# A change to a kernel

A Trainium2 kernel in raw Bass. Each change is traced through the code before it is run; then its result is given, and at the end why.

## The inputs

From the reference program:

~~~python
D_MODEL = 1024
BATCH = 1
SEQ = 2048
DEPTH = 2
CHUNK = 64
N_A_LAYERS = DEPTH // 2
N_B_LAYERS = DEPTH - N_A_LAYERS
RET_HEADS = 4
RET_QK_DIM = D_MODEL // RET_HEADS
RET_V_DIM = 2 * RET_QK_DIM
RET_WIDTH = RET_HEADS * RET_V_DIM
SWA_HEADS = 16
SWA_KV_HEADS = 2
SWA_GROUP = SWA_HEADS // SWA_KV_HEADS
SWA_HEAD_DIM = 64
SWA_WIDTH = SWA_HEADS * SWA_HEAD_DIM
WINDOW = 128
WINDOW_CHUNKS = WINDOW // CHUNK
ROPE_THETA = 10000.0
EPS = 1e-6
NEG_INF = -1e30
kernel_name = "yoco_retention_swa_sink_hybrid"
_drawn_inputs = setup_inputs
def setup_inputs(seed: int = 0) -> dict:
    key = jax.random.key(seed)
    ks = jax.random.split(key, 12)
    f32 = jnp.float32
    x = jax.random.normal(ks[0], (BATCH, SEQ, D_MODEL), f32)
    ret_norm = 1.0 + 0.02 * jax.random.normal(ks[1], (N_A_LAYERS, D_MODEL), f32)
    ret_w_in = jax.random.normal(ks[2], (N_A_LAYERS, D_MODEL, 2 * D_MODEL + 2 * RET_WIDTH), f32) * D_MODEL ** -0.5
    ret_w_out = jax.random.normal(ks[3], (N_A_LAYERS, RET_WIDTH, D_MODEL), f32) * RET_WIDTH ** -0.5
    kv_norm = 1.0 + 0.02 * jax.random.normal(ks[4], (D_MODEL,), f32)
    w_kv = jax.random.normal(ks[5], (D_MODEL, 2 * SWA_KV_HEADS * SWA_HEAD_DIM), f32) * D_MODEL ** -0.5
    swa_norm = 1.0 + 0.02 * jax.random.normal(ks[6], (N_B_LAYERS, D_MODEL), f32)
    swa_w_in = jax.random.normal(ks[7], (N_B_LAYERS, D_MODEL, 2 * SWA_WIDTH), f32) * D_MODEL ** -0.5
    swa_sinks = 2.0 + jax.random.normal(ks[8], (N_B_LAYERS, SWA_HEADS), f32)
    swa_w_out = jax.random.normal(ks[9], (N_B_LAYERS, SWA_WIDTH, D_MODEL), f32) * SWA_WIDTH ** -0.5
    final_norm = 1.0 + 0.02 * jax.random.normal(ks[10], (D_MODEL,), f32)
    return {"x": x, "ret_norm": ret_norm, "ret_w_in": ret_w_in, "ret_w_out": ret_w_out,
            "kv_norm": kv_norm, "w_kv": w_kv, "swa_norm": swa_norm, "swa_w_in": swa_w_in,
            "swa_sinks": swa_sinks, "swa_w_out": swa_w_out, "final_norm": final_norm}
def setup_inputs(seed=0):
    import zlib
    import numpy as np
    out = dict(_drawn_inputs(seed))
    spreads = {}
    factors = {'kv_norm': 8.0, 'swa_norm': 8.0, 'swa_sinks': 8.0, 'final_norm': 2.923}
    for name, (base, spread) in spreads.items():
        noise = np.random.default_rng([zlib.crc32(name.encode()), seed]).standard_normal(out[name].shape)
        drawn = base * np.exp(spread * noise) if base else spread * noise
        out[name] = __import__('jax').numpy.asarray(drawn.astype(out[name].dtype))
    for name, factor in factors.items():
        out[name] = (out[name] * factor).astype(out[name].dtype)
    return out
~~~

## The kernel

This version passes the check below. Parts that the changes do not touch are left out, as marked.

~~~python
from contextlib import ExitStack
import numpy as np
import concourse.bass as bass
from concourse import mybir
F32 = mybir.dt.float32
F32R = mybir.dt.float32r
I32 = mybir.dt.int32
ALU = mybir.AluOpType
ACT = mybir.ActivationFunctionType
AX_X = mybir.AxisListType.X
P = 128
SEQ, D = 2048, 1024
BT = 512
BLOCKS = SEQ // BT
TT = BT // P
KT = D // P
HEADS, DK, DV = 4, 256, 512
RC = 256
SH, SKV, SD = 16, 2, 64
# ... lines 20 to 26 stand in the diff
POST_CHUNKS = 14
KV, Q0, Q1, O0 = 0, 1, 5, 10
GATE_CHUNK = [3, 3, 4, 4, 7, 7, 8, 9]
HALF_CHUNKS = (8, 9)
# ... lines 31 to 33 left out
    def __init__(self, sem, head=0, post=0, unit=1, credit=0):
        self.sem, self.head, self.post = sem, head, post
        self.unit, self.credit = unit, credit
        self.total = HEADS * head + post
class Place:
    def __init__(self, section, b=0, h=None):
        self.section, self.b, self.h = section, b, h
    def __call__(self, c, n):
        if self.section == "start":
            return n * c.unit
        base = c.credit + n
        if self.section == "post":
            base += HEADS * c.head
        assert base > 0
        value = self.b * (c.total * c.unit) + base * c.unit
        if self.section == "head" and c.head:
            value = value + self.h * (c.head * c.unit)
        return value
def build(nc, x, x_t, stream, rope_a, rope_b, mask, ident, ret_cols, gains, sinks, fnorm, out):
    with ExitStack() as ctx:
        def sb(name, shape, dt=F32):
            return ctx.enter_context(nc.sbuf_tensor(name, shape, dt))
        def count(name, **kw):
            return Count(ctx.enter_context(nc.semaphore(name)), **kw)
        ps = ctx.enter_context(nc.psum_tensor("ps", [P, 8, 512], F32))
# ... lines 59 to 63 left out
        hres = sb("hres", [P, TT, D])
        xhi = sb("xhi", [P, KT, BT], F32R)
        xlo = sb("xlo", [P, KT, BT], F32R)
        state = sb("state", [P, HEADS * 2 * DV])
        kwin = sb("kwin", [P, SKV, 10, CH])
        vwin = sb("vwin", [P, 2, 2, TT, P], F32R)
        idt = sb("idt", [P, P])
        ones = sb("ones", [P, P])
        cosa = sb("cosa", [P, 2, BT])
        cosb = sb("cosb", [P, 2, TT * 32])
        tri = sb("tri", [P, 2 * RC])
        rcol = sb("rcol", [P, HEADS * 16])
# ... lines 76 to 89 stand in the diff
        ov2 = sb("ov2", [P, 4])
        ors = sb("ors", [P, 4])
# ... lines 92 to 107 left out
        vhl = [fr[:, 6144 + i * 2048:6144 + (i + 1) * 2048].rearrange("p (t e) -> p t e", t=TT) for i in range(2)]
# ... lines 109 to 112 left out
        ff = sb("ff", [P, 10240])
        rot = ff[:, 0:1024].rearrange("p (d t) -> p d t", d=2)
        sinp = ff[:, 1024:2048].rearrange("p (d t) -> p d t", d=2)
        on = ff[:, 0:2048].rearrange("p (t e) -> p t e", t=TT)
        sg = ff[:, 2048:4096].rearrange("p (t e) -> p t e", t=TT)
# ... lines 118 to 122 left out
        rrow = cosa[:, 0, :]
        rdiag = ff[:, 8704:9216].rearrange("p (t k) -> p t k", t=TT)
        qrot = ff[:, 9216:9728]
        qsin = ff[:, 9728:10240]
# ... lines 127 to 138 stand in the diff
        w_stored = [count(f"w_stored{i}", head=4, post=7, unit=16) for i in range(2)]
        w_used = count("w_used", head=8, post=14, credit=2)
        ropes_loaded = count("ropes_loaded", post=2, unit=16, credit=2)
        x_loaded = count("x_loaded", post=1, unit=16, credit=1)
# ... lines 143 to 161 stand in the diff
        rrow_mm = count("inverse_rms_row", post=1)
# ... lines 163 to 170 left out
        v_hi = count("v_hi", head=4)
        v_lo = count("v_lo", head=4)
# ... lines 173 to 189 left out
        o_rstd = count("o_rstd", head=1)
# ... lines 191 to 194 left out
        g_silu = count("g_silu", head=4)
# ... lines 196 to 214 left out
        q2_tr = count("q_transposed", post=8)
        q2_out = count("q_stored", post=8)
        g2_mm = count("gate_tile", post=3)
        g2_scaled = count("gate_scaled", post=8)
        g2_silu = count("gate_silu", post=8)
        qk = count("qk", post=16)
# ... lines 221 to 238 left out
        h2_add = count("h_added_window", post=8, credit=5)
# ... lines 240 to 246 stand in the diff
            return [w[c % 2].rearrange("p (k n) -> p k n", k=kt) for w in (whi, wlo)]
        def chunk_gain(n):
            c = n - HEADS * HEAD_CHUNKS
            if c < 0 or c >= O0:
                return None
            if c == KV:
                return 1, 0, KT, CHUNK
            if c in (Q0, Q0 + 1, Q1, Q1 + 1):
                return 2, 4 * ((c - Q0) % 2), 4, CHUNK
# ... lines 256 to 264 stand in the diff
                post = n - HEADS * HEAD_CHUNKS
                row = n - (post > HALF_CHUNKS[0])
                first = CHUNK // 2 if post == HALF_CHUNKS[1] else 0
                return stream[row * P:(row + 1) * P, first:first + width(n)]
            def store_chunk(n):
# ... lines 270 to 280 stand in the diff
            for i in range(2):
                sp.wait_ge(w_stored[i].sem, 16 * (BLOCK_CHUNKS // 2))
            def load_split(at, c, src, width):
                sp.wait_ge(w_used.sem, at(w_used, c - 1))
                sp.dma_start(whl[c % 2][:, :, 0:width].bitcast(F32), src).then_inc(w_ready[c % 2].sem, 16)
            with sp.Fori(1, BLOCKS) as b:
# ... lines 287 to 291 left out
                for c in range(POST_CHUNKS):
                    n = HEADS * HEAD_CHUNKS + c
                    load_split(at, c, split_w[n * P:(n + 1) * P, :, 0:width(n)], width(n))
        @block.gpsimd
        def _(pool):
            for n, c in enumerate(credited):
                pool.memset(junk[:, n:n + 1], 0.0).then_inc(c.sem, c.credit * c.unit)
            pool.memset(junk[:, len(credited):len(credited) + 1], 0.0).then_inc(inits.sem, 1)
# ... lines 300 to 313 stand in the diff
                if n >= 2:
                    pool.wait_ge(w_stored[n % 2].sem, 16 * (n // 2))
                if chunk_gain(n) is None:
                    ins = pool.tensor_scalar(whi[n % 2], raw[n % 2][:, :], 1.0, 1.0, ALU.mult, ALU.mult)
                else:
                    norm, first_kt, kts, width = chunk_gain(n)
                    hi, src = [v[:, 0:width].rearrange("p (k n) -> p k n", k=kts) for v in (whi[n % 2], raw[n % 2])]
                    for k in range(kts):
# ... lines 322 to 344 stand in the diff
                pe.matmul(dst, lhs[0], rhs[0], start=start, stop=False)
                pe.matmul(dst, lhs[0], rhs[1], start=False, stop=False)
                return pe.matmul(dst, lhs[1], rhs[0], start=False, stop=stop)
            def over_tokens(t, bank, c, width, xs, first_kt, kts, start, stop):
                w = chunk_view(c, kts)
                for k in range(kts):
                    tok = slice(t * P, (t + 1) * P)
                    mm = three(ps[:, bank, 0:width], [v[:, first_kt + k, tok] for v in xs],
                               [v[:, k, 0:width] for v in w], start and k == 0, stop and k == kts - 1)
                return mm
# ... lines 355 to 390 stand in the diff
                            pe.wait_ge(rope_mul.sem, at(rope_mul, t + 2))
                        mm = over_tokens(t, t, 2, DV, xs, 0, 4, True, False)
                    mm.then_inc(w_used.sem, 1)
                    pe.wait_ge(rope_rot.sem, at(rope_rot, 4))
                    pe.wait_ge(h_add.sem, at(h_add, 0))
                    pe.wait_ge(h2_add.sem, at(h2_add, 0))
# ... lines 397 to 469 left out
                    for n in range(2):
                        w_wait(at, 7 + n - 1)
                        w = chunk_view(6 + n, 4)
                        for t in range(TT):
                            pe.wait_ge(yt_lo.sem, at(yt_lo, t + 1))
                            for e in range(4):
                                mm = three(ps[:, 4 * n + t, :], [v[:, e, t * P:(t + 1) * P] for v in ythl],
                                           [v[:, e, :] for v in w], e == 0, e == 3)
# ... lines 478 to 483 stand in the diff
                    if k == 4:
# ... lines 485 to 632 left out
                for n in range(2):
# ... lines 634 to 653 stand in the diff
                act.dma_start(xt[:, 4 * i:4 * i + 4, :],
                              x_t[bass.ds(blk * P, P), i * 4 * BT:(i + 1) * 4 * BT].rearrange("p (k t) -> p k t", k=4)
                              ).then_inc(xt_loaded[i].sem, 16)
            def load_ropes(blk):
                act.dma_start(cosa[:, :, :], rope_a[bass.ds(blk * P, P), :].rearrange("p (a t) -> p a t", a=2)).then_inc(ropes_loaded.sem, 16)
# ... lines 659 to 689 stand in the diff
                    act.wait_ge(rope_rot.sem, at(rope_rot, 2))
                    act.activation(qhl[0], rot, ACT.Copy).then_inc(q_hi.sem, 1)
                    act.wait_ge(rope_rot.sem, at(rope_rot, 4))
                    act.activation(khl[0], krot, ACT.Copy).then_inc(k_hi.sem, 1)
                    act.wait_ge(a_new.sem, at(a_new, 0))
                    act.sem_inc(passed, 1)
                    act.activation(rhl[0].rearrange("p d e -> p (d e)"), st, ACT.Copy, scale=col(12)).then_inc(r_hi.sem, 1)
                    act.wait_ge(kt_mm.sem, at(kt_mm, 1))
                    act.activation(kthl[0].rearrange("p t d -> p (t d)"), ps[:, 6:8, :].rearrange("p a c -> p (a c)"),
                                   ACT.Copy).then_inc(kt_hi.sem, 1)
                    act.wait_ge(s_mm.sem, at(s_mm, 2))
# ... lines 701 to 717 stand in the diff
                                       ACT.Copy).then_inc(yt_hi.sem, 1)
# ... lines 719 to 722 left out
                    for t in range(TT):
                        if t < 3:
# ... lines 725 to 731 stand in the diff
                if first:
# ... lines 733 to 746 stand in the diff
                for t in range(TT):
                    act.activation(vwin[:, 0, 1, t, :], ps[:, t, P:2 * P], ACT.Copy, scale=rstd[:, t:t + 1]).then_inc(v2_hi.sem, 1)
# ... lines 749 to 772 left out
                for s in range(18):
# ... lines 774 to 792 left out
                    if s in (10, 11):
                        if s == 10:
                            act.wait_ge(y2.sem, at(y2, 16))
# ... lines 796 to 872 stand in the diff
                if chunk_gain(n) is None:
                    ins = dve.tensor_tensor(wlo[n % 2], raw[n % 2][:, :], whi[n % 2].bitcast(F32), ALU.subtract)
                else:
                    norm, first_kt, kts, width = chunk_gain(n)
                    lo, hi, src = [v[:, 0:width].rearrange("p (k n) -> p k n", k=kts) for v in (wlo[n % 2], whi[n % 2], raw[n % 2])]
                    for k in range(kts):
# ... lines 879 to 901 stand in the diff
                    r_flat = [r.rearrange("p d e -> p (d e)") for r in rhl]
                    def rope(n, dst):
                        both = [P, 2, BT]
                        dve.tensor_tensor(rot, ps[:, 2 * n:2 * n + 2, :], cosa[:, 0:1, :].broadcast_to(both), ALU.mult).then_inc(rope_mul.sem, 1)
                        dve.tensor_tensor(sinp, ps[:, 2 * n:2 * n + 2, :], cosa[:, 1:2, :].broadcast_to(both), ALU.mult).then_inc(rope_mul.sem, 1)
# ... lines 907 to 913 stand in the diff
                    dve.wait_ge(q_hi.sem, at(q_hi, 1))
                    less_hi(qhl[1], rot, qhl[0], q_lo)
                    if first:
# ... lines 917 to 923 left out
                    dve.wait_ge(r_hi.sem, at(r_hi, 1))
# ... lines 925 to 930 stand in the diff
                    for c in range(2):
                        dve.wait_ge(s_mm.sem, at(s_mm, c + 1))
                        dve.tensor_tensor(smask[:, c, :], ps[:, 4 + c, :], tri[:, :], ALU.mult).then_inc(s_masked.sem, 1)
# ... lines 934 to 938 left out
                    if first:
# ... lines 940 to 946 stand in the diff
                        dve.scalar_tensor_tensor(st, st, col(12), ps[:, 2 * c:2 * c + 2, :].rearrange("p d e -> p (d e)"),
                                                 ALU.mult, ALU.add).then_inc(a_new.sem, times)
# ... lines 949 to 982 left out
                    def add_to_h(n, t):
# ... lines 984 to 987 left out
                        cols = hres[:, t, n * 512:(n + 1) * 512]
# ... lines 989 to 994 stand in the diff
# ... lines 995 to 1010 left out
                if first:
# ... lines 1012 to 1018 stand in the diff
                dve.tensor_copy(vwin[SD:P, :, 0, 0, :], vwin[SD:P, :, 1, 3, :].bitcast(F32)).then_inc(v_carry.sem, 1)
                for k in range(KT):
                    dve.wait_ge(x_hi.sem, at(x_hi, k + 1))
# ... lines 1022 to 1028 stand in the diff
                spread(rstd, rdiag_done)
# ... lines 1030 to 1158 left out
                for f in range(4, 8):
                    dve.tensor_tensor(sgt[:, f, :], held[:, f - 4, :], sgt[:, f, :], ALU.mult).then_inc(y2_gated.sem, 1)
                for f in range(4, 8):
                    split_y(f)
# ... lines 1163 to 1169 stand in the diff
                    else:
# ... lines 1171 to 1197 stand in the diff
            one_block(BLOCKS - 1, False, True)
# ... lines 1199 to 1209 left out
    mask = (k * P + j <= i).astype(np.float32).reshape(P, 2 * RC)
    cols = np.zeros((P, HEADS, 16))
# ... lines 1212 to 1228 left out
        for base in (2 * D, 2 * D + HEADS * DV):
# ... lines 1230 to 1242 left out
    gains = np.stack([v.reshape(KT, P).T for v in (inputs["ret_norm"][0], inputs["kv_norm"], inputs["swa_norm"][0])], axis=1)
    s = inputs["swa_sinks"][0].reshape(SKV, 2, 2, 2).transpose(3, 1, 2, 0).reshape(2, 1, 8)
    sinks = np.broadcast_to(s, (2, CH, 8)).reshape(P, 2, 4)
# ... lines 1246 to 1262 left out
~~~

## The check

Each version is built for the chip and then run in the instruction-level simulator with its race detector on. The run must end, and the outputs must be finite and agree with the reference within bounds. A version can fail by a data race, a semaphore race, a deadlock, NaN or inf, wrong values, a read of memory that it has not written, or a refusal by the build. The simulator fills memory that was never written with NaN and refuses most reads of bytes that still belong to an earlier tile.

## Change 1, to the kernel above

~~~diff
--- before.py
+++ after.py
@@ -20,7 +20,7 @@
 CH = 64
 NCH = BT // CH
 EPS = 1e-6
-RSQRT_STEPS = 15
+X_ORDER = (4, 5, 6, 7, 0, 1, 2, 3)
 NEG = -1e30
 CHUNK = 2048
 HEAD_CHUNKS = 8
@@ -76,14 +76,15 @@
         gain = sb("gain", [P, 3, KT])
         sink = sb("sink", [P, 2, 4])
         nprev = sb("nprev", [P, 1])
-        mhalf = sb("mhalf", [P, 4])
+        mhalf = sb("mhalf", [P, 16])
         ssq = sb("ssq", [P, 4])
         rstd = sb("rstd", [P, 4])
         ms = sb("ms", [P, 4])
-        nwa = sb("nwa", [P, 4])
-        xms = sb("xms", [P, 4])
+        xssq = sb("xssq", [P, 16])
+        xms = sb("xms", [P, 16])
+        xall = sb("xall", [P, 16])
         xrstd = sb("xrstd", [P, 4])
-        nwb = sb("nwb", [P, 4])
+        vcol = sb("vcol", [P, HEADS, 4])
         bst = sb("bst", [P, TT, 6])
         mv = sb("mv", [P, TT, 2])
         ov = sb("ov", [P, 4])
@@ -127,12 +128,11 @@
         fn = ff[:, 9216:10240]
         xt = ff[:, 0:4096].rearrange("p (k t) -> p k t", k=KT)
         held = ff[:, 0:2048].rearrange("p (f t) -> p f t", f=4)
-        sqacc = ff[:, 8192:8704]
-        xrow = sqacc
-        sqtmp = ff[:, 9216:10240].rearrange("p (a t) -> p a t", a=2)
-        squares = ff[:, 0:4096].rearrange("p (t d) -> p t d", t=TT)
+        squares = ff[:, 4096:8192].rearrange("p (t d) -> p t d", t=TT)
+        xtok = ff[:, 6144:10240].rearrange("p (t d) -> p t d", t=TT)
         consts = count("consts_loaded")
         inits = count("memory_initialised")
+        gain_loaded = count("gains_loaded")
         w_loaded = [count(f"w_loaded{i}", head=4, post=7, unit=16) for i in range(2)]
         w_hi = count("w_hi", head=8, post=14)
         w_ready = [count(f"w_ready{i}", head=4, post=7, unit=16) for i in range(2)]
@@ -143,19 +143,20 @@
         out_stored = count("out_stored", post=4, unit=16, credit=1)
         fn_loaded = count("fn_loaded", post=1, unit=16)
         xt_loaded = [count(f"xt_loaded{i}", post=1, unit=16, credit=1) for i in range(2)]
-        sq_done = count("x_squares", post=8, credit=8)
-        sq_added = count("x_squares_added", post=7, credit=7)
-        ss_mm = count("x_square_sums", post=1, credit=1)
-        xms_done = count("x_mean_squares", post=1, credit=1)
-        xrstd_done = count("x_inverse_rms", post=1, credit=1)
+        xsq_sum = count("x_square_sums", post=1)
+        xtok_loaded = count("x_rows_loaded", post=1, unit=16)
+        xms_done = count("x_mean_squares", post=1)
+        xrstd_done = count("x_inverse_rms", post=1)
         xdiag_done = count("x_inverse_rms_spread", post=1, credit=1)
         xrow_mm = count("x_inverse_rms_row", post=1, credit=1)
-        xrow_done = count("x_inverse_rms_row_stored", post=1, credit=1)
-        xn_done = count("x_normed", post=8, credit=8)
+        ropes_scaled = count("ropes_scaled", post=1, credit=1)
+        vcol_step = count("x_inverse_rms_chosen", post=1, credit=1)
+        vcol_done = count("v_scales", post=1, credit=1)
         x_hi = count("x_hi", post=16, credit=8)
         x_lo = count("x_lo", post=16, credit=8)
         sq_sum = count("sq_sum", post=8)
-        rsqrt_step = count("rsqrt_step", post=2 * RSQRT_STEPS)
+        ms_done = count("mean_squares", post=2)
+        rstd_done = count("inverse_rms", post=2)
         ht_done = count("h_transposed", post=8)
         cosb_scaled = count("cosb_scaled", post=1)
         rdiag_done = count("inverse_rms_spread", post=1)
@@ -240,7 +241,7 @@
         fin = count("final_normed", post=4)
         nprev_set = count("nprev_set", post=1, credit=1)
         credited = [w_used, out_stored, a_new, o_mm, h_add, h2_add, nprev_set]
-        INITS, CONSTS = 7, 5
+        INITS, CONSTS = 7, 4
         passed = ctx.enter_context(nc.semaphore("waits_passed"))
         block = ctx.enter_context(nc.Block())
         def chunk_view(c, kt):
@@ -256,9 +257,7 @@
             return 2, 0, KT, CHUNK // 2 if c in HALF_CHUNKS else CHUNK
         @block.sync
         def _(sp):
-            for dst, src in ((idt[:, :], ident), (tri[:, :], mask), (rcol[:, :], ret_cols),
-                             (gain[:, :, :], gains), (sink[:, :, :], sinks)):
-                sp.dma_start(dst, src).then_inc(consts.sem, 16)
+            sp.dma_start(gain[:, :, :], gains).then_inc(gain_loaded.sem, 16)
             def width(n):
                 return CHUNK // 2 if n - HEADS * HEAD_CHUNKS in HALF_CHUNKS else CHUNK
             def raw_source(n):
@@ -270,11 +269,13 @@
                 sp.wait_ge(w_ready[n % 2].sem, 16 * (n // 2 + 1))
                 sp.dma_start(split_w[n * P:(n + 1) * P, :, 0:width(n)],
                              whl[n % 2][:, :, 0:width(n)].bitcast(F32)).then_inc(w_stored[n % 2].sem, 16)
-            sp.wait_ge(inits.sem, 1)
             for n in range(BLOCK_CHUNKS):
                 if n >= 2:
                     sp.wait_ge(w_ready[n % 2].sem, 16 * (n // 2))
                 sp.dma_start(raw[n % 2][:, 0:width(n)], raw_source(n)).then_inc(w_loaded[n % 2].sem, 16)
+                if n == 0:
+                    for dst, src in ((idt[:, :], ident), (rcol[:, :], ret_cols), (tri[:, :], mask), (sink[:, :, :], sinks)):
+                        sp.dma_start(dst, src).then_inc(consts.sem, 16)
                 if n >= 1:
                     store_chunk(n - 1)
             store_chunk(BLOCK_CHUNKS - 1)
@@ -300,14 +301,15 @@
             pool.memset(mhalf[:, :], -0.5).then_inc(inits.sem, 1)
             pool.memset(ones[:, :], 1.0).then_inc(inits.sem, 1)
             pool.memset(nprev[:, :], NEG).then_inc(inits.sem, 1)
-            pool.memset(state[:, :], 0.0).then_inc(inits.sem, 1)
-            pool.memset(kwin[:, :, :, :], 0.0).then_inc(inits.sem, 1)
-            pool.memset(vwin[:, :, :, :, :].bitcast(F32), 0.0).then_inc(inits.sem, 1)
-            pool.wait_ge(inits.sem, INITS)
-            pool.wait_ge(consts.sem, 16 * CONSTS)
-            def x_root(at):
-                pool.wait_ge(xms_done.sem, at(xms_done, 1))
-                pool.tensor_tensor(xrstd[:, :], xms[:, :], mhalf[:, :], ALU.pow).then_inc(xrstd_done.sem, 1)
+            pool.wait_ge(inits.sem, 4)
+            pool.wait_ge(gain_loaded.sem, 16)
+            def x_root(n):
+                cols = slice(4, 16) if n else slice(0, 4)
+                pool.wait_ge(xms_done.sem, n + 1)
+                pool.tensor_tensor(xall[:, cols], xms[:, cols], mhalf[:, cols], ALU.pow).then_inc(xrstd_done.sem, 1)
+            def h_root(at, n):
+                pool.wait_ge(ms_done.sem, at(ms_done, n))
+                pool.tensor_tensor(rstd[:, :], ms[:, :], mhalf[:, 0:4], ALU.pow).then_inc(rstd_done.sem, 1)
             def round_chunk(n):
                 pool.wait_ge(w_loaded[n % 2].sem, 16 * (n // 2 + 1))
                 pool.wait_ge(w_used.sem, n + 1)
@@ -322,23 +324,37 @@
                         ins = pool.tensor_scalar(hi[:, k, :], src[:, k, :], gain[:, norm, first_kt + k:first_kt + k + 1], 1.0, ALU.mult, ALU.mult)
                 ins.then_inc(w_hi.sem, 1)
             round_chunk(0)
-            x_root(Place("start"))
+            pool.memset(vwin[:, :, :, :, :].bitcast(F32), 0.0).then_inc(inits.sem, 1)
             def o_root(at):
                 pool.wait_ge(o_var.sem, at(o_var, 1))
-                pool.tensor_tensor(ors[:, :], ov2[:, :], mhalf[:, :], ALU.pow).then_inc(o_rstd.sem, 1)
+                pool.tensor_tensor(ors[:, :], ov2[:, :], mhalf[:, 0:4], ALU.pow).then_inc(o_rstd.sem, 1)
             for h in range(HEADS):
                 for c in range(HEAD_CHUNKS):
                     if h > 0 or c > 0:
                         round_chunk(h * HEAD_CHUNKS + c)
+                    if h == 0 and c == 1:
+                        x_root(0)
+                    if h == 3 and c == 6:
+                        x_root(1)
                     if c == 5:
                         o_root(Place("head", 0, h))
             for c in range(POST_CHUNKS):
                 round_chunk(HEADS * HEAD_CHUNKS + c)
-            x_root(Place("post", 0))
-            with pool.Fori(1, BLOCKS) as b:
+                if c == Q0:
+                    h_root(Place("post", 0), 1)
+            h_root(Place("post", 0), 2)
+            with pool.Fori(1, BLOCKS - 1) as b:
                 with pool.Fori(0, HEADS) as h:
                     o_root(Place("head", b, h))
-                x_root(Place("post", b))
+                h_root(Place("post", b), 1)
+                h_root(Place("post", b), 2)
+            with pool.Fori(0, HEADS) as h:
+                o_root(Place("head", BLOCKS - 1, h))
+            at = Place("post", BLOCKS - 1)
+            h_root(at, 1)
+            for t in range(TT):
+                pool.wait_ge(ms_done.sem, at(ms_done, 2 + t))
+                pool.tensor_tensor(rstd[:, t:t + 1], ms[:, t:t + 1], mhalf[:, 0:1], ALU.pow).then_inc(rstd_done.sem, 1)
         @block.tensor
         def _(pe):
             def three(dst, lhs, rhs, start, stop):
@@ -355,36 +371,32 @@
             xs = [xhi, xlo]
             def w_wait(at, c):
                 pe.wait_ge(w_ready[c % 2].sem, at(w_ready[c % 2], c // 2 + 1))
-            def next_square_sums(at):
-                pe.wait_ge(sq_added.sem, at(sq_added, 7))
-                for t in range(TT):
-                    mm = pe.matmul(ps[:, 0, t:t + 1], sqacc[:, t * P:(t + 1) * P], ones[:, 0:1], start=True, stop=True)
-                mm.then_inc(ss_mm.sem, 1)
-            def next_rms_row(at):
+            def next_rms_row(at, bank):
                 pe.wait_ge(xdiag_done.sem, at(xdiag_done, 1))
                 for t in range(TT):
-                    mm = pe.matmul(ps[:, 0, t * P:(t + 1) * P], rdiag[:, t, :], idt[:, :], start=True, stop=True)
+                    mm = pe.matmul(ps[:, bank, t * P:(t + 1) * P], rdiag[:, t, :], idt[:, :], start=True, stop=True)
                 mm.then_inc(xrow_mm.sem, 1)
-            pe.wait_ge(consts.sem, 16 * CONSTS)
-            pe.wait_ge(inits.sem, INITS)
-            next_square_sums(Place("start"))
-            next_rms_row(Place("start"))
             def one_block(b, first, last):
-                with pe.Fori(0, HEADS) as h:
+                def one_head(h, begin=False):
                     at = Place("head", b, h)
                     pe.wait_ge(h_add.sem, at(h_add, -4))
                     pe.wait_ge(h2_add.sem, at(h2_add, -4))
-                    pe.wait_ge(xrow_done.sem, at(xrow_done, 0))
+                    if not begin:
+                        pe.wait_ge(ropes_scaled.sem, at(ropes_scaled, 0))
                     for c in (0, 1):
                         w_wait(at, c)
                         w = chunk_view(c, KT)
-                        for k in range(KT):
+                        for n, k in enumerate(X_ORDER):
                             if c == 0:
-                                pe.wait_ge(x_lo.sem, at(x_lo, k + 1 - KT))
+                                pe.wait_ge(x_lo.sem, at(x_lo, n + 1 - KT))
                             for f in range(2):
                                 mm = three(ps[:, 2 * c + f, :], [v[:, k, f * P:(f + 1) * P] for v in w],
-                                           [v[:, k, :] for v in xs], k == 0, k == KT - 1)
+                                           [v[:, k, :] for v in xs], n == 0, n == KT - 1)
                         mm.then_inc(w_used.sem, 1)
+                        if begin and c == 0:
+                            pe.wait_ge(consts.sem, 16 * CONSTS)
+                            pe.wait_ge(inits.sem, INITS)
+                            next_rms_row(Place("start"), 4)
                     w_wait(at, 3 - 1)
                     for t in range(TT):
                         if t % 2 == 0:
@@ -478,6 +490,10 @@
                             mm.then_inc(out_mm.sem if t < 3 else w_used.sem, 1)
                             if n == 0 and t == 0:
                                 transpose_y(3)
+                if first:
+                    one_head(0, True)
+                with pe.Fori(1 if first else 0, HEADS) as h:
+                    one_head(h)
                 at = Place("post", b)
                 pe.wait_ge(h_add.sem, at(h_add, -4))
                 for k in range(KT):
@@ -634,20 +650,18 @@
                     w_wait(at, O0 + 3 + n - 1)
                     for t in range(TT):
                         window_out(n, 1, t)
-                        if n == 0 and t == 1:
+                        if n == 0 and t == 3 and not last:
                             pe.wait_ge(h2_add.sem, at(h2_add, 1))
-                            next_square_sums(at)
-                        if n == 0 and t == 3:
-                            next_rms_row(at)
+                            next_rms_row(at, 0)
             one_block(0, True, False)
             with pe.Fori(1, BLOCKS - 1) as b:
                 one_block(b, False, False)
             one_block(BLOCKS - 1, False, True)
         @block.scalar
         def _(act):
-            def square_sums(at, first):
-                for t in range(TT):
-                    if first == 4:
+            def square_sums(at, final):
+                for t in range(TT):
+                    if final:
                         act.wait_ge(h2_add.sem, at(h2_add, 5 + t))
                     act.activation(squares[:, t, :], hres[:, t, :], ACT.Square, accum_out=ssq[:, t:t + 1]).then_inc(sq_sum.sem, 1)
             def load_xt(i, blk):
@@ -659,31 +673,38 @@
                 act.dma_start(cosb[:, :, :], rope_b[bass.ds(blk * P, P), :].rearrange("p (a t) -> p a t", a=2)).then_inc(ropes_loaded.sem, 16)
             def load_x(blk):
                 act.dma_start(hres[:, :, :], x[bass.ds(blk * BT, BT), :].rearrange("(t p) d -> p t d", p=P)).then_inc(x_loaded.sem, 16)
-            def next_squares(at):
-                for n in range(KT):
-                    k = (n + 4) % KT
-                    if k % 4 == 0:
-                        act.wait_ge(xt_loaded[k // 4].sem, at(xt_loaded[k // 4], 1))
-                    if n >= 3:
-                        act.wait_ge(sq_added.sem, at(sq_added, n - 2))
-                    dst = sqacc if n == 0 else sqtmp[:, n % 2, :]
-                    act.activation(dst, xt[:, k, :], ACT.Square).then_inc(sq_done.sem, 1)
-            def next_hi(at):
-                for k in range(KT):
-                    act.wait_ge(xn_done.sem, at(xn_done, k + 1))
+            def next_hi(at, half):
+                act.wait_ge(xt_loaded[half].sem, at(xt_loaded[half], 1))
+                for k in range(4 * half, 4 * half + 4):
                     act.activation(xhi[:, k, :], xt[:, k, :], ACT.Copy, scale=gain[:, 0, k:k + 1]).then_inc(x_hi.sem, 1)
+            def load_rows(blk):
+                act.dma_start(xtok, x[blk * BT:(blk + 1) * BT, :].rearrange("(t p) d -> p t d", p=P)).then_inc(xtok_loaded.sem, 16)
+            def row_squares(blk):
+                act.wait_ge(xtok_loaded.sem, 16 * blk)
+                for t in range(TT):
+                    ins = act.activation(xtok[:, t, :], xtok[:, t, :], ACT.Square, accum_out=xssq[:, 4 * blk + t:4 * blk + t + 1])
+                ins.then_inc(xsq_sum.sem, 1)
             load_xt(1, 0)
             load_xt(0, 0)
-            next_squares(Place("start"))
+            load_x(0)
             load_ropes(0)
-            load_x(0)
+            load_rows(1)
+            act.wait_ge(gain_loaded.sem, 16)
+            next_hi(Place("start"), 1)
+            next_hi(Place("start"), 0)
+            act.wait_ge(x_loaded.sem, 16 * 2)
+            for t in range(TT):
+                ins = act.activation(ps[:, 6:8, :].rearrange("p a c -> p (a c)"), hres[:, t, :], ACT.Square, accum_out=xssq[:, t:t + 1])
+            ins.then_inc(xsq_sum.sem, 1)
             act.wait_ge(consts.sem, 16 * CONSTS)
             act.wait_ge(inits.sem, INITS)
-            next_hi(Place("start"))
+            def store_out(blk):
+                for t in range(TT):
+                    act.wait_ge(fin.sem, Place("post", blk)(fin, t + 1))
+                    act.dma_start(out[bass.ds(blk * BT + t * P, P), :], hres[:, t, :]).then_inc(out_stored.sem, 16)
             def one_block(b, first, last):
-                def one_head(h):
+                def one_head(h, seam=False):
                     at = Place("head", b, h)
-                    n0 = h * HEAD_CHUNKS if first else None
                     col = lambda n: rcol[:, bass.ds(h * 16 + n, 1)]
                     st = state[:, bass.ds(h * (2 * DV), 2 * DV)]
                     act.wait_ge(o_mm.sem, at(o_mm, 0))
@@ -701,17 +722,28 @@
                     for c in range(2):
                         act.wait_ge(s_masked.sem, at(s_masked, c + 1))
                         act.activation(shl[0][:, c].rearrange("p k q -> p (k q)"), smask[:, c, :], ACT.Copy).then_inc(s_hi.sem, 1)
+                    if seam:
+                        store_out(b - 1)
+                    act.wait_ge(vcol_done.sem, at(vcol_done, 0))
                     for t in range(TT):
                         if t < 3:
                             act.wait_ge(v_mm.sem, at(v_mm, t + 1))
                         else:
                             act.wait_ge(w_used.sem, at(w_used, 4))
                         act.sem_inc(passed, 1)
-                        act.activation(vhl[0][:, t, :], ps[:, t, :], ACT.Copy, scale=col(t)).then_inc(v_hi.sem, 1)
+                        act.activation(vhl[0][:, t, :], ps[:, t, :], ACT.Copy, scale=vcol[:, h, t:t + 1]).then_inc(v_hi.sem, 1)
                     act.wait_ge(a_new.sem, at(a_new, 1))
                     act.wait_ge(o_cross.sem, at(o_cross, 1))
                     act.sem_inc(passed, 1)
                     act.activation(rhl[0].rearrange("p d e -> p (d e)"), st, ACT.Copy, scale=col(12)).then_inc(r_hi.sem, 1)
+                    if seam:
+                        act.wait_ge(out_stored.sem, Place("post", b - 1)(out_stored, 4))
+                        load_x(b)
+                    if first and h < BLOCKS - 1:
+                        row_squares(h + 1)
+                        if h + 2 < BLOCKS:
+                            act.wait_ge(xsq_sum.sem, h + 2)
+                            load_rows(h + 2)
                     def yt_to_hi(t):
                         act.wait_ge(yt_mm.sem, at(yt_mm, t + 1))
                         act.activation(ythl[0][:, :, t * P:(t + 1) * P], ps[:, 4 + t, :].rearrange("p (e c) -> p e c", e=4),
@@ -725,7 +757,7 @@
                             act.wait_ge(g_mm.sem, at(g_mm, t + 1))
                         else:
                             act.wait_ge(w_used.sem, at(w_used, 6))
-                        act.activation(sg[:, t, :], ps[:, t, :], ACT.Silu).then_inc(g_silu.sem, 1)
+                        act.activation(sg[:, t, :], ps[:, t, :], ACT.Silu, scale=xrstd[:, t:t + 1]).then_inc(g_silu.sem, 1)
                         if t >= 1:
                             yt_to_hi(t - 1)
                     yt_to_hi(3)
@@ -733,14 +765,14 @@
                     for h in range(HEADS):
                         one_head(h)
                 else:
-                    with act.Fori(0, HEADS) as h:
+                    one_head(0, True)
+                    with act.Fori(1, HEADS) as h:
                         one_head(h)
-                n0 = HEADS * HEAD_CHUNKS
                 at = Place("post", b)
                 for k in range(KT):
                     act.wait_ge(ht_done.sem, at(ht_done, k + 1))
                     act.activation(xhi[:, k, :], ps[:, k, :], ACT.Copy).then_inc(x_hi.sem, 1)
-                square_sums(at, 0)
+                square_sums(at, False)
                 act.activation(kwin[:, :, 5, :], kwin[:, :, 9, :], ACT.Copy).then_inc(k_carry.sem, 1)
                 act.wait_ge(k_parts.sem, at(k_parts, 2))
                 act.wait_ge(v_carry.sem, at(v_carry, 1))
@@ -796,77 +828,54 @@
                         split_y(2 * (s - 10))
                         split_y(2 * (s - 10) + 1)
                     if s == 16:
-                        act.wait_ge(qk.sem, at(qk, 16))
-                        load_xt(1, b + 1)
-                        act.wait_ge(g2_scaled.sem, at(g2_scaled, 8))
-                        load_ropes(b + 1)
+                        if not last:
+                            act.wait_ge(qk.sem, at(qk, 16))
+                            load_xt(1, b + 1)
+                            act.wait_ge(g2_scaled.sem, at(g2_scaled, 8))
+                            load_ropes(b + 1)
+                        act.wait_ge(q2_tr.sem, at(q2_tr, 8))
+                        act.dma_start(fn[:, :], fnorm.partition_broadcast(P)).then_inc(fn_loaded.sem, 16)
                 for f in range(4, 8):
                     act.wait_ge(y2_gated.sem, at(y2_gated, f - 3))
                     split_y(f)
-                load_xt(0, b + 1)
-                next_squares(at)
                 if not last:
-                    next_hi(at)
-                act.wait_ge(sq_added.sem, at(sq_added, 7))
-                act.dma_start(fn[:, :], fnorm.partition_broadcast(P)).then_inc(fn_loaded.sem, 16)
-                square_sums(at, 4)
-                for t in range(TT):
-                    act.wait_ge(fin.sem, at(fin, t + 1))
-                    act.dma_start(out[bass.ds(b * BT + t * P, P), :], hres[:, t, :]).then_inc(out_stored.sem, 16)
-                if not last:
-                    act.wait_ge(out_stored.sem, at(out_stored, 4))
-                    load_x(b + 1)
+                    load_xt(0, b + 1)
+                    next_hi(at, 1)
+                    next_hi(at, 0)
+                square_sums(at, True)
+                if last:
+                    store_out(b)
             one_block(0, True, False)
             with act.Fori(1, BLOCKS - 1) as b:
                 one_block(b, False, False)
             one_block(BLOCKS - 1, False, True)
             act.wait_ge(out_stored.sem, 16 * (1 + 4 * BLOCKS))
-            act.wait_ge(ropes_loaded.sem, 16 * (2 + 2 * BLOCKS))
         @block.vector
         def _(dve):
             def less_hi(dst, src, hi, c):
                 return dve.tensor_tensor(dst, src, hi.bitcast(F32), ALU.subtract).then_inc(c.sem, 1)
             def scaled_less_hi(dst, src, scale, hi, c):
                 return dve.scalar_tensor_tensor(dst, src, scale, hi.bitcast(F32), ALU.mult, ALU.subtract).then_inc(c.sem, 1)
-            def inverse_root(at, n, squares):
-                base = n * RSQRT_STEPS
-                def step(i, ins):
-                    ins.then_inc(rsqrt_step.sem, 1)
-                    dve.wait_ge(rsqrt_step.sem, at(rsqrt_step, base + i))
+            def mean_square(at, n, squares):
                 dve.wait_ge(sq_sum.sem, at(sq_sum, squares))
-                step(1, dve.tensor_scalar(ms[:, :], ssq[:, :], 1.0 / D, EPS, ALU.mult, ALU.add))
-                step(2, dve.tensor_scalar(nwa[:, :].bitcast(I32), ms[:, :].bitcast(I32), 1, None, ALU.logical_shift_right))
-                step(3, dve.tensor_scalar(nwb[:, :].bitcast(I32), nwa[:, :].bitcast(I32), -1.0, float(0x5F3759DF), ALU.mult, ALU.add))
-                for i in range(3):
-                    src, dst = nwb, rstd if i == 2 else nwb
-                    step(4 * i + 4, dve.tensor_tensor(nwa[:, :], src[:, :], src[:, :], ALU.mult))
-                    step(4 * i + 5, dve.tensor_tensor(nwa[:, :], nwa[:, :], ms[:, :], ALU.mult))
-                    step(4 * i + 6, dve.tensor_scalar(nwa[:, :], nwa[:, :], -0.5, 1.5, ALU.mult, ALU.add))
-                    step(4 * i + 7, dve.tensor_tensor(dst[:, :], src[:, :], nwa[:, :], ALU.mult))
-            def add_next_squares(at):
-                for k in range(1, KT):
-                    dve.wait_ge(sq_done.sem, at(sq_done, k + 1))
-                    if k > 1:
-                        dve.wait_ge(sq_added.sem, at(sq_added, k - 1))
-                    dve.tensor_tensor(sqacc, sqacc, sqtmp[:, k % 2, :], ALU.add).then_inc(sq_added.sem, 1)
-            def next_mean_square(at):
-                dve.wait_ge(ss_mm.sem, at(ss_mm, 1))
-                dve.tensor_scalar(xms[:, :], ps[:, 0, 0:4], 1.0 / D, EPS, ALU.mult, ALU.add).then_inc(xms_done.sem, 1)
+                dve.tensor_scalar(ms[:, :], ssq[:, :], 1.0 / D, EPS, ALU.mult, ALU.add).then_inc(ms_done.sem, 1)
             def spread(root, c):
                 dve.tensor_tensor(rdiag, ones[:, :].unsqueeze(1).broadcast_to([P, TT, P]),
                                   root[:, :].unsqueeze(2).broadcast_to([P, TT, P]), ALU.mult).then_inc(c.sem, 1)
-            def spread_next_root(at):
-                dve.wait_ge(xrstd_done.sem, at(xrstd_done, 1))
+            def next_root(at, blk):
+                dve.tensor_copy(xrstd[:, :], xall[:, bass.ds(blk * 4, 4)]).then_inc(vcol_step.sem, 1)
+                dve.wait_ge(vcol_step.sem, at(vcol_step, 1))
+                dve.tensor_tensor(vcol[:, :, :], rcol[:, :].rearrange("p (h c) -> p h c", h=HEADS)[:, :, 0:4],
+                                  xrstd[:, :].unsqueeze(1).broadcast_to([P, HEADS, 4]), ALU.mult).then_inc(vcol_done.sem, 1)
                 spread(xrstd, xdiag_done)
-            def next_norm(at, k):
-                if k == 0:
-                    dve.wait_ge(xrow_mm.sem, at(xrow_mm, 1))
-                    dve.tensor_copy(xrow, ps[:, 0, :]).then_inc(xrow_done.sem, 1)
-                    dve.wait_ge(xrow_done.sem, at(xrow_done, 1))
-                dve.tensor_tensor(xt[:, k, :], xt[:, k, :], xrow, ALU.mult).then_inc(xn_done.sem, 1)
-            def next_lo(at, first, k):
-                dve.wait_ge(x_hi.sem, at(x_hi, first + k + 1))
-                dve.wait_ge(xn_done.sem, at(xn_done, k + 1))
+            def scale_ropes(at, bank):
+                dve.wait_ge(ropes_loaded.sem, at(ropes_loaded, 2))
+                dve.wait_ge(xrow_mm.sem, at(xrow_mm, 1))
+                dve.tensor_tensor(cosa[:, :, :], cosa[:, :, :], ps[:, bank:bank + 1, :].broadcast_to([P, 2, BT]),
+                                  ALU.mult).then_inc(ropes_scaled.sem, 1)
+            def next_lo(at, first, n):
+                k = X_ORDER[n]
+                dve.wait_ge(x_hi.sem, at(x_hi, first + n + 1))
                 scaled_less_hi(xlo[:, k, :], xt[:, k, :], gain[:, 0, k:k + 1], xhi[:, k, :], x_lo)
             def split_chunk(n):
                 dve.wait_ge(w_hi.sem, n + 1)
@@ -879,23 +888,33 @@
                         ins = dve.scalar_tensor_tensor(lo[:, k, :], src[:, k, :], gain[:, norm, first_kt + k:first_kt + k + 1],
                                                        hi[:, k, :].bitcast(F32), ALU.mult, ALU.subtract)
                 ins.then_inc(w_ready[n % 2].sem, 16)
+            dve.memset(state[:, :], 0.0).then_inc(inits.sem, 1)
+            dve.memset(kwin[:, :, :, :], 0.0).then_inc(inits.sem, 1)
             at = Place("start")
-            add_next_squares(at)
+            split_chunk(0)
+            for n in range(KT):
+                next_lo(at, 0, n)
+            dve.wait_ge(xsq_sum.sem, 1)
+            dve.tensor_scalar(xms[:, 0:4], xssq[:, 0:4], 1.0 / D, EPS, ALU.mult, ALU.add).then_inc(xms_done.sem, 1)
+            split_chunk(1)
             dve.wait_ge(consts.sem, 16 * CONSTS)
             dve.wait_ge(inits.sem, INITS)
-            split_chunk(0)
-            next_mean_square(at)
-            spread_next_root(at)
-            next_norm(at, 0)
-            for k in range(KT):
-                if k + 1 < KT:
-                    next_norm(at, k + 1)
-                next_lo(at, 0, k)
+            dve.wait_ge(xrstd_done.sem, 1)
+            next_root(at, 0)
+            scale_ropes(at, 4)
+            def norm_tile(blk, t, roots):
+                dve.wait_ge(rstd_done.sem, Place("post", blk)(rstd_done, roots))
+                dve.scalar_tensor_tensor(hres[:, t, :], hres[:, t, :], rstd[:, t:t + 1], fn[:, :],
+                                         ALU.mult, ALU.mult).then_inc(fin.sem, 1)
+            def final_norm(blk):
+                dve.wait_ge(fn_loaded.sem, Place("post", blk)(fn_loaded, 1))
+                for t in range(TT):
+                    norm_tile(blk, t, 2)
             def one_block(b, first, last):
-                def one_head(h):
+                def one_head(h, seam=False):
                     at = Place("head", b, h)
                     n0 = h * HEAD_CHUNKS if first else None
-                    if first:
+                    if first and h > 0:
                         split_chunk(n0 + 1)
                     col = lambda n, m=1: rcol[:, bass.ds(h * 16 + n, m)]
                     st = state[:, bass.ds(h * (2 * DV), 2 * DV)]
@@ -907,7 +926,7 @@
                         dve.wait_ge(rope_mul.sem, at(rope_mul, 2 * n + 2))
                         dve.tensor_tensor(dst[:, 0, :], rot[:, 0, :], sinp[:, 1, :], ALU.subtract).then_inc(rope_rot.sem, 1)
                         dve.tensor_tensor(dst[:, 1, :], rot[:, 1, :], sinp[:, 0, :], ALU.add).then_inc(rope_rot.sem, 1)
-                    dve.wait_ge(ropes_loaded.sem, at(ropes_loaded, 0))
+                    dve.wait_ge(ropes_scaled.sem, at(ropes_scaled, 0))
                     dve.wait_ge(w_used.sem, at(w_used, 1))
                     rope(0, rot)
                     dve.wait_ge(rope_rot.sem, at(rope_rot, 2))
@@ -925,6 +944,8 @@
                     scaled_less_hi(r_flat[1], st, col(12), r_flat[0], r_lo)
                     if first:
                         split_chunk(n0 + 3)
+                    if seam:
+                        final_norm(b - 1)
                     dve.wait_ge(kt_hi.sem, at(kt_hi, 1))
                     less_hi(kthl[1].rearrange("p t d -> p (t d)"), ps[:, 6:8, :].rearrange("p a c -> p (a c)"),
                             kthl[0].rearrange("p t d -> p (t d)"), kt_lo)
@@ -940,7 +961,7 @@
                         split_chunk(n0 + 4)
                     for t in range(TT):
                         dve.wait_ge(v_hi.sem, at(v_hi, t + 1))
-                        scaled_less_hi(vhl[1][:, t, :], ps[:, t, :], col(t), vhl[0][:, t, :], v_lo)
+                        scaled_less_hi(vhl[1][:, t, :], ps[:, t, :], vcol[:, h, t:t + 1], vhl[0][:, t, :], v_lo)
                     def state_update(c, times=1):
                         dve.wait_ge(u_mm.sem, at(u_mm, c + 1))
                         dve.wait_ge(r_lo.sem, at(r_lo, c + 1))
@@ -989,6 +1010,9 @@
                         dve.tensor_tensor(cols, cols, ps[:, 4 * n + t, :], ALU.add).then_inc(h_add.sem, 1)
                     if first:
                         split_chunk(n0 + 6)
+                    if first and h == 3:
+                        dve.wait_ge(xsq_sum.sem, 4)
+                        dve.tensor_scalar(xms[:, 4:16], xssq[:, 4:16], 1.0 / D, EPS, ALU.mult, ALU.add).then_inc(xms_done.sem, 1)
                     dve.wait_ge(x_loaded.sem, at(x_loaded, 0))
                     gate_y(0)
                     gate_y(1)
@@ -1012,7 +1036,8 @@
                     for h in range(HEADS):
                         one_head(h)
                 else:
-                    with dve.Fori(0, HEADS) as h:
+                    one_head(0, True)
+                    with dve.Fori(1, HEADS) as h:
                         one_head(h)
                 n0 = HEADS * HEAD_CHUNKS
                 at = Place("post", b)
@@ -1022,7 +1047,8 @@
                     less_hi(xlo[:, k, :], ps[:, k, :], xhi[:, k, :], x_lo)
                 if first:
                     split_chunk(n0 + Q0)
-                inverse_root(at, 0, 4)
+                mean_square(at, 1, 4)
+                dve.wait_ge(rstd_done.sem, at(rstd_done, 1))
                 tab = cosb[:, :, :].rearrange("p a (t c) -> p a t c", t=TT)
                 dve.tensor_tensor(tab, tab, rstd[:, :].unsqueeze(1).unsqueeze(3).broadcast_to([P, 2, TT, 32]),
                                   ALU.mult).then_inc(cosb_scaled.sem, 1)
@@ -1163,7 +1189,12 @@
                 if first:
                     split_chunk(n0 + O0 + 2)
                     split_chunk(n0 + O0 + 3)
-                add_next_squares(at)
+                if not last:
+                    if first:
+                        dve.wait_ge(xrstd_done.sem, 2)
+                    next_root(at, b + 1)
+                    for n in range(4):
+                        next_lo(at, 8, n)
                 def add_to_h2(n, t):
                     if t < 3:
                         dve.wait_ge(o2_mm.sem, at(o2_mm, 3 * n + t + 1))
@@ -1171,27 +1202,32 @@
                         dve.wait_ge(w_used.sem, at(w_used, O0 + 3 + n))
                     cols = hres[:, t, n * 512:(n + 1) * 512]
                     dve.tensor_tensor(cols, cols, ps[:, 4 * n + t, :], ALU.add).then_inc(h2_add.sem, 1)
-                add_to_h2(0, 0)
-                add_to_h2(0, 1)
-                next_mean_square(at)
-                spread_next_root(at)
-                add_to_h2(0, 2)
-                add_to_h2(0, 3)
+                for t in range(TT):
+                    add_to_h2(0, t)
+                    if not last:
+                        next_lo(at, 8, 4 + t)
                 if not last:
-                    next_norm(at, 0)
-                for k in range(KT):
-                    if not last:
-                        if k + 1 < KT:
-                            next_norm(at, k + 1)
-                        next_lo(at, 8, k)
-                    if k % 2 == 1:
-                        add_to_h2(1, k // 2)
-                inverse_root(at, 1, 8)
-                dve.wait_ge(h2_add.sem, at(h2_add, 8))
-                dve.wait_ge(fn_loaded.sem, at(fn_loaded, 1))
-                for t in range(TT):
-                    dve.scalar_tensor_tensor(hres[:, t, :], hres[:, t, :], rstd[:, t:t + 1], fn[:, :],
-                                             ALU.mult, ALU.mult).then_inc(fin.sem, 1)
+                    scale_ropes(at, 0)
+                    for t in range(TT):
+                        add_to_h2(1, t)
+                    mean_square(at, 2, 8)
+                else:
+                    def mean_square_of(t):
+                        dve.wait_ge(sq_sum.sem, at(sq_sum, 5 + t))
+                        dve.tensor_scalar(ms[:, t:t + 1], ssq[:, t:t + 1], 1.0 / D, EPS, ALU.mult, ALU.add).then_inc(ms_done.sem, 1)
+                    add_to_h2(1, 0)
+                    add_to_h2(1, 1)
+                    mean_square_of(0)
+                    add_to_h2(1, 2)
+                    mean_square_of(1)
+                    dve.wait_ge(fn_loaded.sem, at(fn_loaded, 1))
+                    norm_tile(b, 0, 2)
+                    add_to_h2(1, 3)
+                    mean_square_of(2)
+                    norm_tile(b, 1, 3)
+                    mean_square_of(3)
+                    norm_tile(b, 2, 4)
+                    norm_tile(b, 3, 5)
             one_block(0, True, False)
             with dve.Fori(1, BLOCKS - 1) as b:
                 one_block(b, False, False)
~~~

### Trace

1. The diff, hunk by hunk.
 - Constants: `RSQRT_STEPS` goes and `X_ORDER` comes.
 - SBUF: `mhalf` and `xms` grow to 16 columns; `xssq`, `xall` and `vcol` are new; `nwa` and `nwb` go.
 - Views of `ff`: `squares` moves to 4096:8192, `xtok` is 6144:10240, and `sqacc`, `xrow` and `sqtmp` go.
 - Semaphores: `gain_loaded`, `xsq_sum`, `xtok_loaded`, `ropes_scaled`, `vcol_step`, `vcol_done`, `ms_done` and `rstd_done` are new; five are removed; `CONSTS` becomes 4.
 - SP: gains load first, the other four constants after raw chunk 0, and the `inits` wait goes.
 - Pool: new waits, `x_root(0)`, `x_root(1)`, `h_root`, and the `vwin` memset after chunk 0.
 - PE: `one_head(0, True)` is peeled, and `next_rms_row` uses bank 4 at the start and bank 0 later.
 - ACT: the start sequence is rewritten with row squares through `xtok`, V and gate scales change, output stores move into the next block's head 0.
 - DVE: state memsets, a start without `next_norm`, `next_root`, `scale_ropes`, `final_norm` at the seam, and a per-tile tail for the last block.

2. `CONSTS` and `INITS`. SP now puts `idt`, `rcol`, `tri` and `sink` on `consts`, 4 × 16 = 64, equal to `16 * CONSTS`. For `inits`, pool gives `junk`, `mhalf`, `ones` and `nprev` (4), then `vwin` (5), and DVE gives `state` and `kwin` (7). Pool's own `wait_ge(inits.sem, 4)` could be met by DVE increments in place of its own: pool's increments and DVE's two both land on `inits`. That is a question of which increments satisfy the threshold; it is noted as a possible fault and ranked at the end.

3. SP at the start. Raw chunk 0 is loaded, then the constants, then chunk 1, then `store_chunk(0)`, which waits `w_ready[0] >= 16`. That comes from DVE's `split_chunk(0)`, placed first after the DVE memsets. It needs `w_hi >= 1` from `round_chunk(0)`, which needs `w_loaded[0] >= 16`, `w_used >= 1` (a credit of 2 from pool's memsets) and `gain_loaded`. All have sources ahead of them. No cycle here.

4. ACT's start, in order: `load_xt(1, 0)`, `load_xt(0, 0)`, `load_x(0)`, `load_ropes(0)`, `load_rows(1)`, wait `gain_loaded >= 16`, `next_hi` for half 1, then half 0. With `Place("start")`, `at(xt_loaded[half], 1)` is 1 × 16 = 16, and one DMA on each `xt_loaded` gives 16. The `x_hi` increments reach 8, its credit. DVE's `next_lo` for n = 0 waits `x_hi >= 1` and takes k = 4, which is the first of half 1, so the orders agree. The eight `x_lo` increments give its credit of 8.

5. The next line on ACT is `act.wait_ge(x_loaded.sem, 16 * 2)`, that is 32. Who raises `x_loaded`? The only printed increment is in `load_x`: one `dma_start` with `.then_inc(x_loaded.sem, 16)`. The Trainium skill's DMA page says a DMA adds 16 in all to its semaphore, one per engine with the sequencer making up the rest, so one load gives 16 and not 32.

6. Could a credit supply the other 16? `x_loaded = count(..., post=1, unit=16, credit=1)` has credit 1, but pool's memset loop runs over `credited = [w_used, out_stored, a_new, o_mm, h_add, h2_add, nprev_set]`, and `x_loaded` is not in it. Its credit stands for `load_x(0)` itself. DVE agrees: in head 0 of block 0, `at(x_loaded, 0)` is 0 × 16 + (1 + 0) × 16 = 16, met by that single load. The final `out_stored` wait of `16 * (1 + 4 * BLOCKS)` by contrast does count a memset credit, since `out_stored` is in the list.

7. Could a second `load_x` come before the wait? The other call is `load_x(b)` under `if seam:` in `one_head`, on ACT itself, first run in block 1 head 0. ACT is stopped at the wait ahead of `one_block(0, True, False)`. The value stays at 16 for ever. The left-out lines of ACT lie inside `one_block`, after this wait, and `load_x` is defined on ACT.

8. Spread of the stop. ACT never makes the four `ACT.Square` activations, so `xsq_sum` stays 0. DVE stops at `dve.wait_ge(xsq_sum.sem, 1)`, after `split_chunk(0)` and the eight `next_lo`. Pool finishes `round_chunk(0)` and `round_chunk(1)` at most and stops in `x_root(0)` on `xms_done >= 1`. PE's peeled head finishes chunk 0, since `x_lo` reaches 8, passes `consts` and `inits`, and stops on `xdiag_done`. SP stops at `store_chunk(1)` on `w_ready[1]`. Every engine is parked on a value that only ACT's blocked stream leads to.

9. Other places, briefly. `load_rows(1)` writes `ff` 6144:10240, and `rdiag` is 8704:9216; DVE's `spread(xrstd, xdiag_done)` at the start writes there with no wait on `xtok_loaded`. The DMA page says different DMAs are unordered, so `x_loaded` would not cover `xtok`. That is a genuine unordered write pair, but the `spread` stands after `dve.wait_ge(xsq_sum.sem, 1)` and is never issued. Banks 6 and 7 take the start squares on ACT, while PE chunk 0 writes banks 0 and 1; no conflict.

10. Operands: `ALU.pow` on pool with SBUF tensors keeps the earlier form; ACT writes fp32 into PSUM, which the PSUM page allows; `vcol` uses [P, HEADS, 4] with `rcol` columns 0:4 per head. `scale_ropes` reads one PSUM input and one SBUF input, also within the limit of a single PSUM tensor on VectorE. None of these refuses the kernel by the printed lines.

11. Weighing. The `x_loaded` wait at 32 with only 16 ever arriving is certain on every schedule and comes before the `rdiag` overlap can execute. The shared `inits` threshold in step 2 is a possible earlier report but depends on how increments are attributed. The forecast is a hang, with ACT stuck on `x_loaded` before block 0.

Verdict before the run: it deadlocks (chance of passing: 3 in 100).

### Result

The version failed with a semaphore race.

~~~text
SemaphoreRace: Pool (I-428) waits for semaphore $101 memory_initialised >= 4, which can be met by DVE (I-7877) (incremented it to 1), DVE (I-7878) (incremented it to 2), Pool (I-422) (incremented it to 3), Pool (I-423) (incremented it to 4) and also by Pool (I-422) (incremented it to 3), Pool (I-423) (incremented it to 4), Pool (I-424) (incremented it to 5), Pool (I-425) (incremented it to 6): on hardware the wait may pass after either.
~~~

## Trying a fix

Step 2 found it: Pool's wait for 4 should count I-422 to I-425, yet DVE's memsets I-7877 and I-7878 can replace two. DVE must wait first. Steps 5 and 9 name the hidden `x_loaded` hang and `xtok` overlap, mended too.

~~~diff
--- before.py
+++ after.py
@@ -689,9 +689,8 @@
             load_x(0)
             load_ropes(0)
-            load_rows(1)
             act.wait_ge(gain_loaded.sem, 16)
             next_hi(Place("start"), 1)
             next_hi(Place("start"), 0)
-            act.wait_ge(x_loaded.sem, 16 * 2)
+            act.wait_ge(x_loaded.sem, 16)
             for t in range(TT):
                 ins = act.activation(ps[:, 6:8, :].rearrange("p a c -> p (a c)"), hres[:, t, :], ACT.Square, accum_out=xssq[:, t:t + 1])
@@ -699,4 +698,6 @@
             act.wait_ge(consts.sem, 16 * CONSTS)
             act.wait_ge(inits.sem, INITS)
+            act.wait_ge(xrow_mm.sem, 1)
+            load_rows(1)
             def store_out(blk):
                 for t in range(TT):
@@ -889,4 +890,5 @@
                                                        hi[:, k, :].bitcast(F32), ALU.mult, ALU.subtract)
                 ins.then_inc(w_ready[n % 2].sem, 16)
+            dve.wait_ge(inits.sem, 4)
             dve.memset(state[:, :], 0.0).then_inc(inits.sem, 1)
             dve.memset(kwin[:, :, :, :], 0.0).then_inc(inits.sem, 1)
~~~

DVE's two increments now follow Pool's first four, and the total stays 7. The `x_loaded` wait equals its one load of 16. `load_rows(1)` follows PE's last start read of `rdiag`; that PE work needs nothing later from ACT, so no cycle appears. The main risk is another hidden race, especially in the left-out lines around `ff` or in the new seam. Chance of passing: 66 in 100.

The patched version failed with a data race.

~~~text
RaceCondition: Single-core race (core 0)
WRITE(ps) without proper synchronization with prior op WRITE(ps) which is Activation instruction #14, but this WRITE is only synchronized with Activation instructions through #0.
Prior Instruction I-6261 : ACT Activation wait:S[x_loaded]>=16 out=[dt.float32@ps_set+3072:[[4096, 128], [1, 1024]], dt.float32@xssq_set:[[16, 128], [1, 1]]] in=[dt.float32@hres_set:[[4096, 128], [1, 1024]], 0, 1, 0] func=ActivationFunctionType.Square 
Current Instruction I-6262 : ACT Activation out=[dt.float32@ps_set+3072:[[4096, 128], [1, 1024]], dt.float32@xssq_set+1:[[16, 128], [1, 1]]] in=[dt.float32@hres_set+1024:[[4096, 128], [1, 1024]], 0, 1, 0] func=ActivationFunctionType.Square 
~~~

### A second try, on top of the first

The run shows the semaphore race gone: ACT reached the start squares past `x_loaded` >= 16. A fault that it hid now shows. I-6261 and I-6262 are the first two passes of that loop. Both write 1024 floats at `ps` offset 3072, banks 6 and 7, because change 1 gave all four passes one scratch view; only `xssq` has a separate column per pass. ACT waits for none of its own writes between them, so each later pass repeats the overlap. A repair needs either a wait or an explicit drain per pass, or separate outputs. `squares[:, t, :]` gives four disjoint 1024-column tiles in `ff` 4096:8192. They miss `xt`, which ends at 4096, and the first patch put `load_rows(1)`, whose `xtok` overlaps tiles 2 and 3, after `xrow_mm`, hence after `xsq_sum`. Printed `row_squares` already writes separate tiles.

~~~diff
--- before.py
+++ after.py
@@ -694,5 +694,5 @@
             act.wait_ge(x_loaded.sem, 16)
             for t in range(TT):
-                ins = act.activation(ps[:, 6:8, :].rearrange("p a c -> p (a c)"), hres[:, t, :], ACT.Square, accum_out=xssq[:, t:t + 1])
+                ins = act.activation(squares[:, t, :], hres[:, t, :], ACT.Square, accum_out=xssq[:, t:t + 1])
             ins.then_inc(xsq_sum.sem, 1)
             act.wait_ge(consts.sem, 16 * CONSTS)
~~~

The four outputs no longer overlap, and no count or allocation changes. DVE's waits on `xsq_sum` and ACT's on `xrow_mm` put later writers of these columns behind the squares. Left-out views of `ff` likely stay idle at the start, since block 0 already uses `squares` and `xtok` while raw chunks move. The remaining risk is a further hidden race or a wrong value in the peeled heads or at the seam. Chance of passing: 72 in 100.

The patched version passed the check.

The passing run confirms that all four patched hunks together suffice; the patched version was not run on a chip. Separate `squares` tiles cure the write race. A wait per pass on the old `ps` view would also do. `load_rows(1)` no longer precedes the start squares and the `rdiag` spread, so that overlap is given up. DVE's memsets wait for more than `mhalf`. No run tested the `x_loaded` hunk or the `load_rows` move alone. The report of the second run did not show the semaphore race gone, since ACT reaches the start squares without anything from Pool; the passing run shows it. Nor was the DVE wait the only repair: a semaphore of their own for the two DVE memsets, waited for wherever the full `INITS` is, would also leave Pool's wait one set.

## Why change 1 failed

The rule for the first fault is the message's: a wait must not be met by different sets of increments. Before the change all seven `inits` increments were Pool's, and Pool waited for the full `INITS`, which has one set.

The second fault has its rule in the run's report: two writes of the same bytes by ACT need synchronization between them, and issue order on ACT alone is not taken as that synchronization. The four start squares wrote one `ps` view with no wait between them. Before the change the start squares were those of `next_squares`, which wrote `sqacc` and then the two halves of `sqtmp`, with a wait on `sq_added` before each reuse of a half.

On a chip this wait likely does no harm (not run). With at most two DVE increments, two must be Pool's. The GPSIMD page makes completion wait for all eight cores and the TensorE page calls each Q7 strictly FIFO, so those two are likely the first two, and the second is the `mhalf` memset, the only one of these memsets that Pool's later printed code reads.

The trace in hindsight. Step 2 found the line: `wait_ge(inits.sem, 4)` "could be met by DVE increments in place of its own". Step 11 then set it below the hang as something that "depends on how increments are attributed". The sets were never enumerated; with two unordered DVE increments the race was certain, not possible. The two DVE memsets and Pool's wait need nothing from ACT, so the stall on ACT could not keep them from executing.

Steps 5 to 7 stand by the printed code: `act.wait_ge(x_loaded.sem, 16 * 2)` has one 16 ahead of it. The patched version waits for 16 there, and the hang itself was not run. Step 9's overlap of `xtok` and `rdiag` also stands by the printed code; the patched version orders it, and no run reported it.

Step 9 cleared banks 6 and 7 with "no conflict" after comparing ACT with PE only. It did not compare ACT's four passes with each other, which is where the second fault lay. Step 1 miscounted the removed semaphores: six go, not five (`sq_done`, `sq_added`, `ss_mm`, `xrow_done`, `xn_done`, `rsqrt_step`), which does not bear on either fault.

To carry over. When a change makes a second engine increment a counting semaphore, list for every wait below the full total which sets of increments can reach it; more than one set is a semaphore race, even if the data needed is ready in each. Check scratch outputs too: one view written by several ACT passes needs those passes ordered by waits, directly or through another engine, or by explicit drains, or a separate tile for each.
